# A change to a kernel

A Trainium2 kernel in raw Bass. Each change is traced through the code before it is run; then its result is given, and at the end why.

## The inputs

From the reference program:

~~~python
D_MODEL = 1024
BATCH = 1
SEQ = 512
DEPTH = 1
DEC_BATCH = 1
DEC_SEQ = 256
PAST_LEN = 128
N_META = 16
HEAD_DIM = 64
N_HEADS = 8
N_KV = 2
GROUP = N_HEADS // N_KV
ATTN_WIDTH = N_HEADS * HEAD_DIM
KV_WIDTH = N_KV * HEAD_DIM
WINDOW = 128
BLOCK = 128
ROPE_THETA = 10000.0
HY_WIDTH = D_MODEL // 2
HY_ORDER = 2
HY_PROJ = (HY_ORDER + 1) * HY_WIDTH
SHORT_CONV = 3
FILT_EMB = 33
FILT_BANDS = (FILT_EMB - 1) // 2
FILT_HIDDEN = 64
FILT_OUT = 2 * HY_ORDER * HY_WIDTH
DECAY_TARGET = 1e-2
FAST_DECAY_PCT = 0.3
SLOW_DECAY_PCT = 1.5
N_EXPERTS = 16
CAPACITY_FACTOR = 2
D_EXPERT = 2048
EPS = 1e-6
IN_COLS = ATTN_WIDTH + 2 * KV_WIDTH + HY_PROJ + 2 * D_MODEL
SPLITS = [ATTN_WIDTH, ATTN_WIDTH + KV_WIDTH, ATTN_WIDTH + 2 * KV_WIDTH,
          ATTN_WIDTH + 2 * KV_WIDTH + HY_PROJ, ATTN_WIDTH + 2 * KV_WIDTH + HY_PROJ + D_MODEL]
kernel_name = 'hybrid_swa_hyena_ec_moe_encoder'
F32 = jnp.float32
~~~

## The kernel

This version passes the check below. Parts that the changes do not touch are left out, as marked.

~~~python
import math
from contextlib import ExitStack
import numpy as np
import concourse.bass as bass
from concourse import mybir
F32 = mybir.dt.float32
F32R = mybir.dt.float32r
U32 = mybir.dt.uint32
ALU = mybir.AluOpType
ACT = mybir.ActivationFunctionType
AX = mybir.AxisListType
P = 128
BANK = 512
D = 1024
KT = D // P
N_META = 16
SEQS = (512, 256)
LENS = tuple(s + N_META for s in SEQS)
# ... lines 19 to 21 left out
TOK_TILES = [(t, min(P, T - t)) for t in range(0, T, P)]
HEAD_DIM = 64
# ... lines 24 to 29 left out
HYW = D // 2
# ... lines 31 to 40 left out
SLOTS = sum(CAPS)
EPS = 1e-6
# ... lines 43 to 158 left out
class Semaphores:
# ... lines 160 to 165 left out
    def end_stage(self):
        self.nc.clear_and_free_semaphores(self.held)
        self.nc.all_engine_barrier()
        self.held = []
def linked(eng, sem):
    n = [0]
    def link(ins):
        n[0] += 1
        ins.then_inc(sem, 1)
        eng.wait_ge(sem, n[0])
# ... lines 176 to 218 left out
def sum_weights(nc, g, j):
    both = g.wraw[:, :, j * P:(j + 1) * P].rearrange("k (r o) c -> k r o c", r=2)
    dst = g.wsum[:, :, :].rearrange("k (r o) c -> k r o c", r=2)
    nc.gpsimd.tensor_tensor(dst[:, 0, :, :], both[:, 0, :, :], both[:, 1, :, :], ALU.add)
    nc.gpsimd.tensor_tensor(dst[:, 1, :, :], both[:, 0, :, :], both[:, 1, :, :], ALU.subtract).then_inc(g.w_sum, 1)
def hyena_buffers(g):
    sb, sem = g.sb, g.nc.alloc_semaphore
# ... lines 226 to 281 left out
    g.ahead_in, g.back_in = [sem(f"hy_ahead{s}") for s in range(2)], [sem(f"hy_back{s}") for s in range(2)]
    g.dec_in = [sem(f"hy_dec_in{k}") for k in range(3)]
    g.vx_in = [sem(f"hy_vx_{x}{k}") for x in ("long", "short") for k in range(2)]
    g.w_pad, g.wo_hi, g.wo_lo, g.f_hi, g.f_lo, g.pads = [sem(f"hy_{x}") for x in ("wout_pad", "wout_hi", "wout_lo", "feat_hi", "feat_lo", "pads")]
# ... lines 286 to 288 left out
def load_decay(sp, g, i):
    s, j = UNITS[TURNS[i][0]]
    d, done = g.decay[i % 3], g.dec_in[i % 3]
    c = slice(j * P, (j + 1) * P)
# ... lines 293 to 304 left out
def stage_mix(g):
    nc, io, S = g.nc, g.io, g.sem
# ... lines 307 to 324 left out
    gain = sb("mix_gain", [P, D])
    h = [sb("tokens", [P, D]) for _ in range(2)]
    n = [sb("normed", [P, D]) for _ in range(2)]
    junk = sb("squares", [P, D])
# ... lines 329 to 350 left out
    h += [sb("tokens", [P, D]) for _ in range(2)]
# ... lines 352 to 362 left out
    (tok_in, tok_in2, tok_in3, tok_in4, table_set, const_in, rows_in, w_in0, w_in1, w_in2, squared, meaned, rooted, normed, n_turned, hi_out, lo_out,
     w_hi, w_lo, prod, taken, conv_out, uc_store0, uc_store1, rope_own,
     rope_sin_done, plain, roped, v_own, pads, taps_turned, taps_out, rope_tab, v_turned, v_out) = S(
# ... lines 366 to 368 left out
    filt_in, filt_mm, filt_own, filt_sine = S("filt_in filt_mm filt_own filt_sine")
    gain_in, ones_set, gain_out, first_hi, first_lo = S("gain_in ones_set gain_out first_w_hi first_w_lo")
    one_more, gated = S("gate_one_more gate_inverted")
    at_in, scored, masked, prep, exped, summed, divided, turned, copied, pv, o_out, at_own = S(
# ... lines 373 to 395 left out
    def sync(sp):
# ... lines 397 to 421 left out
        sp.dma_start(gain[0:1, :], io["norm_mix_g"]).then_inc(gain_in, 16)
# ... lines 423 to 483 left out
    def tensor(pe):
# ... lines 485 to 519 left out
        def score(b, i):
# ... lines 521 to 527 left out
            r = slice(kv * HEAD_DIM, (kv + 1) * HEAD_DIM)
# ... lines 529 to 578 left out
        for b in range(2):
            last = nc.tensor.matmul(gain_rows[:, b, :], ones[:, :], gain[0:1, b * BANK:(b + 1) * BANK], start=True, stop=True)
# ... lines 581 to 604 left out
    def scalar(act):
        def take_hi(c):
# ... lines 607 to 609 left out
            act.activation(whi[c % 2][:, :, :], raw[c % 3][:, :, :], ACT.Copy).then_inc(w_hi, 1)
        def take_first_hi(sub):
            cols = slice(sub * P, (sub + 1) * P)
            act.wait_ge(w_in[0], 64)
            act.activation(whi[0][:, :, cols], raw[0][:, :, cols], ACT.Copy).then_inc(first_hi, 1)
        def turn_out(i):
            t0, m = TOK_TILES[i]
            for b in range(2):
                act.wait_ge(n_turned, 2 * i + b + 1)
                act.activation(nhi[:, 4 * b:4 * b + 4, t0:t0 + m], turn_tile(tp[(2 * i + b) % 4])[:, :, 0:m], ACT.Copy)\
                   .then_inc(hi_out, 1)
        def sine(layer):
            act.wait_ge(filt_own, 8 * (layer + 1))
            act.activation(fa[:, :], fx[:, :], ACT.Sin).then_inc(filt_sine, 1)
            if layer == 2:
                act.wait_ge(filt_sine, 3)
                act.activation(g.feat_hl[0:H, :], fa[:, :], ACT.Copy).then_inc(g.f_hi, 1)
        def take(a, halves=(0, 1)):
# ... lines 628 to 641 left out
            for k in halves:
                act.wait_ge(prod, turn_at(a, k))
                b = acc[k]
                if kind == "hy":
                    u = upad[a % 2]
                    if k == 0:
                        last = act.activation(u[:, 1:1 + HALF], b[:, 0:HALF], ACT.Copy)
                    else:
                        act.activation(u[:, 1 + HALF:1 + LENS[0]], b[:, 0:LENS[0] - HALF], ACT.Copy)
                        last = act.activation(u[:, 2 + LENS[0]:2 + T], b[:, LENS[0] - HALF:HALF], ACT.Copy)
                elif kind == "gate":
                    if gt + 1 < len(SLOTS_BY_TILE):
                        last = act.activation(sg[gt % 2][:, k, :], b[:, 0:HALF], ACT.Exp, scale=-1.0)
                    else:
                        last = act.activation(sg[gt % 2][:, k, :], b[:, 0:HALF], ACT.Sigmoid)
                elif a == V_TILE:
                    last = act.activation(vt[:, k * HALF:(k + 1) * HALF], b[:, 0:HALF], ACT.Copy)
                else:
                    first = act.activation(qr[rp % 2][:, k, :], b[:, 0:HALF], ACT.Copy)
                    if rp == LAST_ROPED:
                        first.then_inc(plain, 1)
                    for x in range(4):
                        last = act.activation(qs[rp % 2][32 * x:32 * x + 32, k, :],
                                              b[32 * (x ^ 1):32 * (x ^ 1) + 32, 0:HALF], ACT.Copy)
                last.then_inc(taken, 1)
        def exp_head(b, hd):
# ... lines 668 to 671 left out
            act.activation(s[b % 2][0:lq, hd, 0:nk], s[b % 2][0:lq, hd, 0:nk], ACT.Exp, bias=k[0:lq, 2, hd:hd + 1],
                           scale=HEAD_DIM ** -0.5, accum_out=k[0:lq, 4, hd:hd + 1])
            if hd == N_HEADS - 1:
                act.activation(k[0:lq, 3, :], k[0:lq, 3, :], ACT.Exp).then_inc(exped, 1)
        def divide(b):
            lq, nk = BLOCKS[b][1], BLOCKS[b][3]
            act.wait_ge(summed, b + 1)
            for hd in range(N_HEADS):
                last = act.activation(s[b % 2][0:lq, hd, 0:nk], s[b % 2][0:lq, hd, 0:nk], ACT.Copy,
                                      scale=small[b % 2][0:lq, 5, hd:hd + 1])
            last.then_inc(divided, 1)
        def copy_probs(b, i):
# ... lines 684 to 689 left out
            act.activation(pt[u % 4][0:m, :, 0:lq], tr[u % 3][0:m, :].rearrange("p (j q) -> p j q", j=GROUP)[:, :, 0:lq],
                           ACT.Copy).then_inc(copied, 1)
        act.wait_ge(table_set, 1)
        act.activation(table[:, :], table[:, :], ACT.Sqrt).then_inc(table_set, 1)
# ... lines 694 to 700 left out
        def root_of(i):
            m = TOK_TILES[i][1]
            act.wait_ge(meaned, i + 1)
            act.activation(ss[0:m, ntok + i:ntok + i + 1], ss[0:m, i:i + 1], ACT.Sqrt).then_inc(rooted, 1)
# ... lines 705 to 737 left out
        for gt, (slot, b) in enumerate(SLOTS_BY_TILE):
# ... lines 739 to 756 left out
            if gt in WOUT_AT:
# ... lines 758 to 762 left out
                act.activation(g.wtaps[j][0][0:H, :], both, ACT.Copy).then_inc(g.wo_hi, 1)
                act.activation(g.wtaps[j][0][H:P, :], both, ACT.Copy).then_inc(g.wo_hi, 1)
        take(FIRST_GATE + len(SLOTS_BY_TILE) - 1, (1,))
    def vector(dve):
# ... lines 767 to 773 left out
        def convolve(m):
# ... lines 775 to 779 left out
            nc.vector.tensor_scalar(y[:, :], u[:, 0:T + 1], tap[0], tap[3], ALU.mult, ALU.add).then_inc(conv_out, 1)
            dve.wait_ge(conv_out, 3 * m + 1)
            nc.vector.scalar_tensor_tensor(part[:, :], u[:, 1:T + 2], tap[1], y[:, :], ALU.mult, ALU.add).then_inc(conv_out, 1)
            dve.wait_ge(conv_out, 3 * m + 2)
            nc.vector.scalar_tensor_tensor(y[:, :], u[:, 2:T + 3], tap[2], part[:, :], ALU.mult, ALU.add).then_inc(conv_out, 1)
        def rotate(rp):
# ... lines 786 to 790 left out
            nc.vector.tensor_tensor(qr[rp % 2][:, :, :], qr[rp % 2][:, :, :], cosT[:, :, :], ALU.mult).then_inc(rope_own, 1)
            if rp == LAST_ROPED:
                dve.wait_ge(taken, 2 * ROPED[rp] + 2)
                nc.vector.tensor_tensor(qs[rp % 2][:, :, :], qs[rp % 2][:, :, :], sinT[:, :, :], ALU.mult).then_inc(rope_sin_done, 1)
            dve.wait_ge(rope_own, rp + 1)
            dve.wait_ge(rope_sin_done, rp + 1)
            nc.vector.tensor_tensor(qk[:, at, :].rearrange("p (a c) -> p a c", a=2), qr[rp % 2][:, :, :],
                                    qs[rp % 2][:, :, :], ALU.add).then_inc(roped, 1)
        flink = linked(dve, filt_own)
        def sine_argument(layer):
            dve.wait_ge(filt_mm, layer + 1)
            for b in range(2):
                flink(nc.vector.tensor_scalar(fx[:, b * HALF:(b + 1) * HALF], sc[b][0:H, 0:HALF], col[:, layer:layer + 1],
                                              col[:, 3:4], ALU.add, ALU.mult))
            flink(nc.vector.tensor_scalar(fk[:, :], fx[:, :], 1.0 / TWO_PI, MAGIC, ALU.mult, ALU.add))
            flink(nc.vector.tensor_scalar(fk[:, :], fk[:, :], MAGIC, None, ALU.subtract))
            flink(nc.vector.scalar_tensor_tensor(fy[:, :], fk[:, :], -c1, fx[:, :], ALU.mult, ALU.add))
            flink(nc.vector.scalar_tensor_tensor(fx[:, :], fk[:, :], -c2, fy[:, :], ALU.mult, ALU.add))
            flink(nc.vector.scalar_tensor_tensor(fy[:, :], fk[:, :], -c3, fx[:, :], ALU.mult, ALU.add))
            flink(nc.vector.tensor_scalar(fx[:, :], fy[:, :], pi, -pi, ALU.min, ALU.max))
        alink = linked(dve, at_own)
        def mask(b, heads):
# ... lines 813 to 815 left out
            for i in heads:
# ... lines 817 to 819 left out
                nc.vector.tensor_tensor_reduce(s[b % 2][0:lq, hd, 0:nk], sc[kv][0:lq, 0:nk], band[0:lq, m0:m0 + nk],
                                               1.0, NEG, ALU.add, ALU.max, small[b % 2][0:lq, 0, hd:hd + 1]).then_inc(masked, 1)
        def prepare(b):
# ... lines 823 to 825 left out
            alink(nc.vector.scalar_tensor_tensor(k[0:lq, 1, :], k[0:lq, 0, :], HEAD_DIM ** -0.5, sinks[0:lq, :], ALU.mult, ALU.max))
            alink(nc.vector.tensor_scalar(k[0:lq, 2, :], k[0:lq, 1, :], -1.0, None, ALU.mult))
            nc.vector.tensor_tensor(k[0:lq, 3, :], sinks[0:lq, :], k[0:lq, 1, :], ALU.subtract).then_inc(prep, 1)
        def denominators(b):
# ... lines 830 to 832 left out
            alink(nc.vector.tensor_tensor(k[0:lq, 1, :], k[0:lq, 4, :], k[0:lq, 3, :], ALU.add))
# ... lines 834 to 838 left out
            nc.vector.tensor_tensor(s[b % 2][0:lq, :, 0:nk], s[b % 2][0:lq, :, 0:nk],
                                    k[0:lq, 5, :].unsqueeze(2).broadcast_to([lq, N_HEADS, nk]), ALU.mult).then_inc(divided, 1)
# ... lines 841 to 851 left out
        def mean(i):
            m = TOK_TILES[i][1]
            dve.wait_ge(squared, i + 1)
            nc.vector.tensor_scalar(ss[0:m, i:i + 1], ss[0:m, i:i + 1], 1.0 / D, EPS, ALU.mult, ALU.add).then_inc(meaned, 1)
        def norm(i):
            m = TOK_TILES[i][1]
            dve.wait_ge(rooted, i + 1)
            link(nc.vector.reciprocal(ss[0:m, i:i + 1], ss[0:m, ntok + i:ntok + i + 1]))
            if i == 0:
                dve.wait_ge(gain_out, 1)
            if i >= 2:
                dve.wait_ge(n_turned, 2 * (i - 1))
            nc.vector.scalar_tensor_tensor(n[i % 2][0:m, :], h[i % NBUF][0:m, :], ss[0:m, i:i + 1],
                                           gain_rows[0:m, :, :].rearrange("p b c -> p (b c)"),
                                           ALU.mult, ALU.mult).then_inc(normed, 1)
        def take_first_lo(sub):
            cols = slice(sub * P, (sub + 1) * P)
# ... lines 869 to 872 left out
        norm(0)
        mean(1)
        norm(1)
        mean(2)
        take_lo(0)
        norm(2)
        mean(3)
        take_lo(1)
        norm(3)
# ... lines 882 to 885 left out
        norm(4)
        mean(5)
        take_first_lo(1)
        norm(5)
        take_lo(4)
        mean(6)
        norm(6)
# ... lines 893 to 915 left out
        def gate(t):
            dve.wait_ge(taken, 2 * (FIRST_GATE + t) + 2)
            nc.vector.tensor_scalar(sg[t % 2][:, :, :], sg[t % 2][:, :, :], 1.0, 1.0e38, ALU.add, ALU.min).then_inc(one_more, 1)
# ... lines 919 to 955 left out
    def gpsimd(pool):
# ... lines 957 to 962 left out
        for a, (c, kind, i, sub) in enumerate(PROJ_TILES):
# ... lines 964 to 971 left out
            if a in ROPED and a != ROPED[LAST_ROPED]:
                rp = ROPED.index(a)
                pool.wait_ge(taken, 2 * a + 2)
                nc.gpsimd.tensor_tensor(qs[rp % 2][:, :, :], qs[rp % 2][:, :, :], sinT[:, :, :], ALU.mult)\
# ... lines 976 to 1003 left out
def stage_hyena(g):
    nc, io, S = g.nc, g.io, g.sem
# ... lines 1006 to 1013 left out
    (hg, decayed, summed, h_hi, h_lo, kmm, k_out, ztm, zt_hi, zt_lo, fmm, f_mul, y_out, ytm, yt_hi, yt_lo, imm_, gate_mul, z_out) = S(
        "hy_taps_mm hy_decayed hy_taps_summed hy_taps_hi hy_taps_lo hy_spec_mm hy_spec_out hy_zt_mm hy_zt_hi hy_zt_lo hy_fwd_mm hy_fwd_mul "
        "hy_y_out hy_yt_mm hy_yt_hi hy_yt_lo hy_inv_mm hy_gate_mul hy_z_out")
    folded, late_pads = S("hy_folded hy_late_pads")
    x2_in = S("hy_x2_long0 hy_x2_long1 hy_x2_short0 hy_x2_short1")
# ... lines 1019 to 1025 left out
    before = [sum(parts[:i]) for i in range(len(TURNS) + 1)]
# ... lines 1027 to 1030 left out
    which = {u: UNITS[u][1] for u in range(len(UNITS))}
# ... lines 1032 to 1070 left out
    def gpsimd(pool):
        def table_load(tab, dst, sem):
            nc.gpsimd.dma_start(dst[:, :, :, :], io[tab].rearrange("x (t p) w -> p x t w", p=P)).then_inc(sem, 16)
# ... lines 1074 to 1079 left out
        for st in steps:
            if st[0] == "hsum":
# ... lines 1082 to 1087 left out
                nc.gpsimd.tensor_tensor(dst[0:m, 0, :, :], src[0:m, 0, :, :], src[0:m, 1, :, :], ALU.add)
                nc.gpsimd.tensor_tensor(dst[0:m, 1, :, :], src[0:m, 0, :, :], src[0:m, 1, :, :], ALU.subtract).then_inc(summed, 1)
            elif st[0] == "fold":
# ... lines 1091 to 1104 left out
                nc.gpsimd.tensor_tensor(fold[w % 2][:, 2 * k, 0:FOLD], ahead_, back_, ALU.add)
                nc.gpsimd.tensor_tensor(fold[w % 2][:, 2 * k + 1, 0:FOLD], ahead_, back_, ALU.subtract).then_inc(folded, 1)
            elif st[0] == "comb":
# ... lines 1108 to 1119 left out
                nc.gpsimd.tensor_tensor(y[:, i0:i1], B[:, 0, a:a + ni], A[:, 1, a:a + ni], ALU.add).then_inc(y_out, 1)
            elif st[0] == "unfold":
# ... lines 1122 to 1125 left out
                if o == 0:
# ... lines 1127 to 1129 left out
                    nc.gpsimd.tensor_tensor(dst[:, 0, 0:FOLD], a[:, 0, 0:FOLD], b[:, 1, 0:FOLD], ALU.add)
                    nc.gpsimd.tensor_tensor(dst[:, 1, 0:FOLD], b[:, 0, 0:FOLD], a[:, 1, 0:FOLD], ALU.add).then_inc(z_out, 1)
                else:
                    dst = x2[0][which[u] % 2]
                    nc.gpsimd.tensor_tensor(dst[:, 0:FOLD], a[:, 0, 0:FOLD], a[:, 1, 0:FOLD], ALU.add)
# ... lines 1135 to 1197 left out
    def tensor(pe):
# ... lines 1199 to 1209 left out
        for st in steps:
# ... lines 1211 to 1226 left out
            elif st[0] == "kf":
# ... lines 1228 to 1234 left out
                for c in range(2):
                    out = bank(st)[:, c, 0:f]
                    x, cols = int(s == 0 and q != c), slice((2 * q + c) * f, (2 * q + c + 1) * f)
# ... lines 1238 to 1267 left out
            elif st[0] == "fwd":
# ... lines 1269 to 1274 left out
                for c in range(2):
                    out = bank(st)[:, c, 0:f]
                    x, cols = int(s == 0 and q != c), slice((2 * q + c) * f, (2 * q + c + 1) * f)
# ... lines 1278 to 1317 left out
    def scalar(act):
        for st in steps:
            if st[0] == "hhi":
# ... lines 1321 to 1333 left out
                if t < 2:
                    act.activation(hs[i % 2][0][:, t, 0:x, :, :], src[:, 0:x, :, :], ACT.Copy).then_inc(h_hi, 1)
                else:
                    if i < 2:
                        act.wait_ge(pads, 5)
                    act.activation(hs_rest[i % 2][0:m, 0:x, :, :], src[0:m, 0:x, :, :], ACT.Copy)
                    act.activation(hs_rest[i % 2][64:64 + m, 0:x, :, :], src[0:m, 0:x, :, :], ACT.Copy).then_inc(h_hi, 1)
            elif st[0] == "kfout":
# ... lines 1342 to 1350 left out
                act.activation(dst[:, at:at + f], src[:, 0, 0:f], ACT.Identity, bias=skip)
                act.activation(dst[:, at + f:at + 2 * f], src[:, 1, 0:f], ACT.Copy).then_inc(k_out, 1)
            elif st[0] == "zhi":
# ... lines 1354 to 1362 left out
                act.activation(zt[0][:, 0:w, :], split4(src[:, 0, :])[:, 0:w, :], ACT.Copy)
                rest = split4(src[0:r, 1, :])[:, 0:PAIRS[s], :]
                act.activation(zt_rest[0:r, 0:PAIRS[s], :], rest, ACT.Copy)
                act.activation(zt_rest[64:64 + r, 0:PAIRS[s], :], rest, ACT.Copy).then_inc(zt_hi, 1)
            elif st[0] == "yhi":
# ... lines 1368 to 1376 left out
                hi = act.activation(dst, src[:, 0:b, :].rearrange("p b (k c) -> p b k c", k=4), ACT.Copy)
# ... lines 1378 to 1382 left out
                act.activation(yt_rest[0:r, 0:b, :], rest, ACT.Copy)
                act.activation(yt_rest[64:64 + r, 0:b, :], rest, ACT.Copy).then_inc(yt_hi, 1)
            if st == ("yhi", len(TURNS) - 2):
                act.wait_ge(kmm, before[len(TURNS)])
                for i in range(2):
                    act.wait_ge(g.up_w_in[i], 32 if i % 2 == 0 else 16)
                    act.activation(g.wu_hi[i][:, :, :], g.up_w[i][:, :, :], ACT.Copy).then_inc(g.wu_hi_done, 1)
    def vector(dve):
        for st in steps:
# ... lines 1392 to 1396 left out
            if st[0] == "decay":
# ... lines 1398 to 1412 left out
                nc.vector.tensor_tensor(dst[0:m, 0:r, :, :], bank(("hgen", i, t))[0:m, 0:r, 0:2 * P].rearrange("p r (q c) -> p r q c", q=2), d,
                                        ALU.mult).then_inc(decayed, 1)
# ... lines 1415 to 1433 left out
            elif st[0] == "mul":
# ... lines 1435 to 1442 left out
                for c, dst in enumerate((prodA[n % 2], prodB[n % 2])):
                    at = (2 * q + c) * f
                    last = nc.vector.tensor_tensor(dst[:, :, 0:f], zf, kf[s][:, place[i] % 2, at:at + f].unsqueeze(1).broadcast_to([P, 2, f]), ALU.mult)
# ... lines 1446 to 1459 left out
            elif st[0] == "gate":
# ... lines 1461 to 1468 left out
                if s:
# ... lines 1470 to 1475 left out
                    nc.vector.tensor_tensor(dst, ib[:, 0, 0:n], by, ALU.mult).then_inc(gate_mul, 1)
# ... lines 1477 to 1479 left out
                if o == 0:
                    dve.wait_ge(folded, 2 * folds_before[i] + 2)
                    for x in range(2):
                        last = nc.vector.tensor_tensor(gt[x][:, :, 0:FOLD], ib[:, :, 0:FOLD],
                                                       fold[w][:, 2 + x, 0:FOLD].unsqueeze(1).broadcast_to([P, 2, FOLD]), ALU.mult)
                else:
                    by = x2[0][w]
                    nc.vector.tensor_tensor(gt[0][:, :, 0:FOLD], ib[:, :, 0:FOLD], by[:, 0:FOLD].unsqueeze(1).broadcast_to([P, 2, FOLD]), ALU.mult)
                    last = nc.vector.tensor_tensor(gt[1][:, :, 0:FOLD - 2], ib[:, :, FOLD - 2:0:-1],
                                                   by[:, FOLD:n].unsqueeze(1).broadcast_to([P, 2, FOLD - 2]), ALU.mult)
# ... lines 1490 to 1492 left out
NCH = D // WCH
# ... lines 1494 to 1501 left out
def stage_route(g):
    nc, io, S = g.nc, g.io, g.sem
# ... lines 1504 to 1506 left out
    NTOK = len(TOK_TILES)
# ... lines 1508 to 1512 left out
    olo = sb("wo_lo", [P, KT, D], F32R)
# ... lines 1514 to 1518 left out
    ohi = sb("wo_hi", [P, KT, D], F32R)
    assert sb.at <= nc.sbuf_usable_end, sb.at
    sb.at = g.merge_rest_at - 4 * GROUP * WCH * 4
    h = [sb("residual_in", [P, D]) for _ in range(2)]
    hn = [sb("ffn_normed", [P, D]) for _ in range(2)]
    gain = sb("ffn_gain", [P, D])
# ... lines 1525 to 1528 left out
    ss = sb("square_sums", [P, 3, NTOK])
    rs = sb("row_scale", [P, NTOK])
    lg = sb("logits", [P, NTOK, E])
    red = sb("softmax_cols", [P, 2, NTOK])
    EE = 64 + E
    ROWS = (slice(0, E), slice(32, 32 + E), slice(64, EE))
    PART = 2 * P
    WIDE = LENS[0] - PART
    parts = sb("affinity_by_token", [P, NTOK, EE])
# ... lines 1538 to 1546 left out
    (up_in, u_hi, u_lo, sg0, sg1, upd, gd, summed, m_hi, m_lo) = S(
        "mg_up_in mg_u_hi mg_u_lo mg_sg0 mg_sg1 mg_up_done mg_gated mg_sum mg_m_hi mg_m_lo")
    wh, wl = g.wu_hi_done, g.wu_lo_done
    (o_hi, o_lo, hin0, hin1, cin, prod, h2d, sq, mean, root, scaled, hnd, st0, st1, trn, t_act, t_dve, lmm, lgd, exd, afd,
     aft, af_act, own, bd, btd, hst0, hst1, gained, slots, issued) = S(
# ... lines 1552 to 1564 left out
    def row_parts(k):
        return [slice(0, HALF), slice(HALF, T)] if k == 0 else [slice(0, T)]
    def sync(sp):
# ... lines 1568 to 1602 left out
        sp.dma_start(gain[:, :], io["norm_ffn_g"][0].partition_broadcast(P)).then_inc(cin, 16)
# ... lines 1604 to 1609 left out
        for i, (t0, m) in enumerate(TOK_TILES):
# ... lines 1611 to 1614 left out
            if i + 2 < NTOK:
                load(i + 2)
        sp.wait_ge(prod, 2 * NTOK)
        for n in range(3, RING):
            load_chunk(sp, g, n)
        for k in range(2):
            sp.wait_ge(st[k], 16 * ((NTOK + 1 - k) // 2))
            sp.wait_ge(hst[k], 16 * ((NTOK + 1 - k) // 2))
    def scalar(act):
        def weights(i):
# ... lines 1625 to 1627 left out
            act.activation(whi[i % 2][:, :, :], g.up_w[i % 4][:, :, :], ACT.Copy).then_inc(wh, 1)
        def rows(k):
            for c in row_parts(k):
                act.activation(uhi[:, k, c], up(k)[:, c], ACT.Copy).then_inc(u_hi, 1)
        def out_weights(k):
            act.wait_ge(g.w_out_in[k], 16)
            act.activation(ohi[:, k, :], raw[:, k, :], ACT.Copy).then_inc(o_hi, 1)
# ... lines 1635 to 1640 left out
        for m in range(KT):
# ... lines 1642 to 1644 left out
            for b in range(2):
# ... lines 1646 to 1648 left out
                act.activation(mhi[:, m, b * HALF:(b + 1) * HALF], banks[(2 * m + b) % 4][1][:, 0:HALF], ACT.Copy).then_inc(m_hi, 1)
                if 2 <= m < 6:
                    out_weights(2 * (m - 2) + b)
        for i, (t0, m) in enumerate(TOK_TILES):
            if i >= 2:
                act.wait_ge(st[i % 2], 16 * (i // 2))
            for b in range(2):
                act.wait_ge(h2d, 2 * i + b + 1)
                act.activation(hn[i % 2][0:m, b * BANK:(b + 1) * BANK], h[i % 2][0:m, b * BANK:(b + 1) * BANK], ACT.Square,
                               accum_out=ss[0:m, b, i:i + 1]).then_inc(sq, 1)
            act.wait_ge(mean, i + 1)
            act.activation(rs[0:m, i:i + 1], ss[0:m, 2, i:i + 1], ACT.Sqrt).then_inc(root, 1)
# ... lines 1661 to 1663 left out
            act.activation(hT[:, 0:4, 0:m], g.ps[4][:, :].rearrange("p (k t) -> p k t", k=4)[:, :, 0:m], ACT.Copy).then_inc(t_act, 1)
        act.wait_ge(own, NTOK + 4)
        act.activation(lg[:, :, :], lg[:, :, :], ACT.Exp).then_inc(exd, 1)
        act.wait_ge(aft, 1)
        act.activation(af[0][ROWS[1], 0:PART], g.ps[7][ROWS[1], PART:2 * PART], ACT.Copy).then_inc(af_act, 1)
        act.activation(af[0][ROWS[1], PART:WIDE], g.ps[6][ROWS[1], 0:WIDE - PART], ACT.Copy).then_inc(af_act, 1)
        for u in range(4):
            act.wait_ge(g.ring_in[u // 2], 16)
            act.activation(g.ew_hi[u][:, :], g.ring[u // 2][:, u % 2 * HC:(u % 2 + 1) * HC], ACT.Copy).then_inc(g.ew_hi_done, 1)
    def vector(dve):
# ... lines 1674 to 1677 left out
        for m in range(KT):
            dve.wait_ge(sgs[m % 2], 16 * (m // 2 + 1))
            for b in range(2):
# ... lines 1681 to 1687 left out
                nc.vector.tensor_tensor(ga[:, :], part[0], gate[0], ALU.mult)
                nc.vector.tensor_tensor(part[1], part[1], gate[1], ALU.mult).then_inc(gd, 1)
                dve.wait_ge(gd, u + 1)
                nc.vector.tensor_tensor(part[1], part[1], ga[:, :], ALU.add).then_inc(summed, 1)
# ... lines 1692 to 1701 left out
        nc.vector.tensor_tensor(wrg[:, :, :], wr[:, :, :], gcol[:, :].unsqueeze(2).broadcast_to([P, KT, E]), ALU.mult).then_inc(gained, 1)
        for i, (t0, m) in enumerate(TOK_TILES):
            dve.wait_ge(hin[i % 2], total[i + 1][i % 2])
            for b in range(2):
                dve.wait_ge(prod, 2 * i + b + 1)
                nc.vector.tensor_tensor(h[i % 2][0:m, b * BANK:(b + 1) * BANK], acc[i % 2][b][0:m, :],
                                        h[i % 2][0:m, b * BANK:(b + 1) * BANK], ALU.add).then_inc(h2d, 1)
            dve.wait_ge(sq, 2 * i + 2)
            link(nc.vector.tensor_tensor(ss[0:m, 2, i:i + 1], ss[0:m, 0, i:i + 1], ss[0:m, 1, i:i + 1], ALU.add))
            nc.vector.tensor_scalar(ss[0:m, 2, i:i + 1], ss[0:m, 2, i:i + 1], 1.0 / D, EPS, ALU.mult, ALU.add).then_inc(mean, 1)
# ... lines 1712 to 1714 left out
            if i < NTOK - 1:
                nc.vector.scalar_tensor_tensor(hn[i % 2][0:m, :], h[i % 2][0:m, :], rs[0:m, i:i + 1], gain[0:m, :],
                                               ALU.mult, ALU.mult).then_inc(hnd, 1)
# ... lines 1718 to 1721 left out
            if i == NTOK - 1:
                nc.vector.scalar_tensor_tensor(hn[i % 2][0:m, :], h[i % 2][0:m, :], rs[0:m, i:i + 1], gain[0:m, :],
                                               ALU.mult, ALU.mult).then_inc(hnd, 1)
            dve.wait_ge(lmm, i + 1)
            nc.vector.tensor_scalar(lg[0:m, i, :], g.ps[6][0:m, 0:E], rs[0:m, i:i + 1], None, ALU.mult).then_inc(lgd, 1)
        dve.wait_ge(lgd, NTOK)
        link(nc.vector.tensor_reduce(red[:, 0, :], lg[:, :, :], AX.X, ALU.max))
        link(nc.vector.tensor_tensor(lg[:, :, :], lg[:, :, :], red[:, 0, :].unsqueeze(2).broadcast_to([P, NTOK, E]), ALU.subtract))
        link(nc.vector.memset(by_slot[:, :, :], 0.0))
        dve.wait_ge(exd, 1)
        link(nc.vector.tensor_reduce(red[:, 0, :], lg[:, :, :], AX.X, ALU.add))
        link(nc.vector.reciprocal(red[:, 1, :], red[:, 0, :]))
        for rows, a, b in ((ROWS[0], 0, 2), (ROWS[1], 2, 5), (ROWS[2], 4, NTOK)):
            last = nc.vector.tensor_tensor(parts[:, a:b, rows], lg[:, a:b, :], red[:, 1, a:b].unsqueeze(2).broadcast_to([P, b - a, E]),
                                           ALU.mult)
# ... lines 1737 to 1739 left out
        link(nc.vector.tensor_copy(af[0][ROWS[2], 0:LENS[1]], g.ps[6][ROWS[2], LENS[0] - BANK:T - BANK]))
        dve.wait_ge(af_act, 2)
        for r in range(rounds):
            a, b = af[r % 2], af[(r + 1) % 2]
            c = slice(8 * r, 8 * r + 8)
# ... lines 1745 to 1755 left out
        nc.vector.tensor_scalar(both[ROWS[1], 1, 0:c0], ix[ROWS[1], c0 - 1::-1], float(PART), None, ALU.add).then_inc(bd, 1)
        nc.vector.tensor_scalar(both[ROWS[2], 1, c0:SLOTS], ix[ROWS[2], 0:CAPS[1]], float(STARTS[1]), None, ALU.add).then_inc(bd, 1)
# ... lines 1758 to 1765 left out
        nc.vector.tensor_tensor(g.gate_w[0:SLOTS, :], larger, lists[0][2], ALU.add)
        nc.vector.tensor_tensor(tok, lists[1][1], lists[1][2], ALU.add)
        link(nc.vector.tensor_tensor(gap, gap, first, ALU.mult))
        nc.vector.tensor_tensor(g.slot_tok[0:SLOTS, 0:E], gap, tok, ALU.add).then_inc(slots, 1)
        nc.vector.tensor_tensor(g.slot_tok[0:SLOTS, E:E + 1], gap[:, E - 1:E], tok[:, E - 1:E], ALU.add).then_inc(slots, 1)
# ... lines 1771 to 1775 left out
    def gpsimd(pool):
# ... lines 1777 to 1785 left out
        pool.wait_ge(trn, NTOK)
        pool.wait_ge(hnd, NTOK)
        for k in range(2):
            pool.wait_ge(st[k], 16 * ((NTOK + 1 - k) // 2))
            pool.wait_ge(hst[k], 16 * ((NTOK + 1 - k) // 2))
# ... lines 1791 to 1793 left out
    def tensor(pe):
        def product(i, b):
# ... lines 1796 to 1800 left out
            for k in range(KT):
# ... lines 1802 to 1806 left out
                last = three_passes(nc, acc[i % 2][b][0:m, :], mhi[:, k, t0:t0 + m], mlo[:, k, t0:t0 + m],
                                    ohi[:, k, b * BANK:(b + 1) * BANK], olo[:, k, b * BANK:(b + 1) * BANK], k == 0, k == KT - 1)
# ... lines 1809 to 1854 left out
        for i in range(1, NTOK):
# ... lines 1856 to 1859 left out
        turn(NTOK - 1)
        logits(NTOK - 1)
        pe.wait_ge(afd, 1)
        pe.wait_ge(lgd, NTOK)
# ... lines 1864 to 1872 left out
CHUNKS = 12
# ... lines 1874 to 1883 left out
def load_chunk(sp, g, n):
    e, k = divmod(n, CHUNKS)
    src = expert_chunk(g.io, e, k)
    sp.dma_start(g.ring[n % RING][:, :].rearrange("p (t f) -> p t f", t=src.shape[1]), src).then_inc(g.ring_in[n % RING], 16)
def stage_experts(g):
    nc, S = g.nc, g.sem
# ... lines 1890 to 1901 left out
    ye = sb("expert_out", [P, D])
    gain = sb("final_gain", [P, D])
    first_rows = sb("first_rows", [P, D])
    assert sb.at <= g.ew_lo_at, sb.at
    sb.at = g.ex_small
    nxt = sb("slots_next", [P, 1], U32)
    cur = sb("slots_now", [P, 1], U32)
    gcur = sb("gate_now", [P, 1])
    credit = sb("start_credits", [P, 4])
    NTOK = len(TOK_TILES)
    LAST = (E - 1) * CHUNKS
    stat = sb("final_stats", [P, 2 * NTOK + 5])
    eps = sb("epsilon", [P, 1])
    far = sb("row_past_end", [P, 2])
    near = sb("row_number", [P, 3])
    row_of = [sb("out_row", [P, 1], U32) for _ in range(2)]
    assert sb.at <= g.up_rows_at, sb.at
    def ring_part(k, i):
        return ring[k][:, i * D:(i + 1) * D]
    hf = [first_rows, ye] + [ring_part(0, i) for i in range(4)] + [ring_part(1, 0)]
    early_junk = g.pp[3][:, :, :].rearrange("p a b -> p (a b)")
# ... lines 1923 to 1928 stand in the diff
    (nxt_set, cur_set, turned, t_hi, t_lo, used, sg_done, silu_done, hid_done, y_done, scat) = S(
        "ex_next ex_cur ex_turned ex_turned_hi ex_turned_lo ex_used ex_sig ex_silu ex_hid "
        "ex_y_done ex_scattered")
# ... lines 1932 to 1938 stand in the diff
        else:
            eng.wait_ge(fin1 if i < 6 else fin2, 16)
    out_pieces = []
    for i, (t0, m) in enumerate(TOK_TILES):
        for q, y in enumerate(g.out):
            lo, hi = max(t0, STARTS[q] + N_META), min(t0 + m, STARTS[q] + LENS[q])
            if lo < hi:
                out_pieces.append((i, y[0, lo - STARTS[q] - N_META:hi - STARTS[q] - N_META, :], lo - t0, hi - t0))
    gb, ub, tb, yb = [g.ps[0], g.ps[1]], [g.ps[2], g.ps[3]], [g.ps[4], g.ps[5]], [g.ps[6], g.ps[7]]
    TURNS = [(2, "h", 0), (4, "h", 1), (6, "h", 2), (7, "x", 0), (8, "h", 3), (9, "x", 1)]
    NTURN = len(TURNS)
    TURNS_LAST = [(2, "h", 0), (4, "h", 1), (6, "h", 2), (8, "h", 3)]
    def turn_dst(kind, c, half):
        return (hT if kind == "h" else xT)[half][:, 4 * c:4 * c + 4, :]
    def turn_bank(n):
        return tb[n % 2][:, :].rearrange("p (k s) -> p k s", k=4)[:, :, 0:SLOTS]
    def sync(sp):
        sp.wait_ge(gath, 16)
        for n in range(AHEAD, E * CHUNKS):
            if n == LAST + CHUNKS - 2:
                sp.wait_ge(scat, 16 * (E - 1))
                for i in range(2):
                    sp.dma_start(hf[i][:, :], g.accS[i * P:(i + 1) * P, :]).then_inc(fin0, 16)
                ring_free(sp, 0)
                sp.dma_start(ring[0][:, :].rearrange("p (k d) -> p k d", k=4), g.accS[2 * P:6 * P, :].rearrange("(k p) d -> p k d", p=P))\
                  .then_inc(fin1, 16)
            sp.wait_ge(w_lo, 2 * (n - RING + 1))
            load_chunk(sp, g, n)
            if n == 2 * CHUNKS:
                sp.dma_start(gain[:, :], g.io["norm_final_g"].partition_broadcast(P)).then_inc(fgain, 16)
# ... lines 1969 to 1976 stand in the diff
                .then_inc(gath, 16)
        for e in range(E - 1):
            pool.wait_ge(nxt_set, e + 1)
            pool.wait_ge(turned, NTURN * e + 2)
            gather()
            pool.wait_ge(cur_set, 2 * e + 2)
            pool.wait_ge(y_done, e + 2)
            pool.indirect_dma_start(g.accS[:, :], bass.IndirectOffsetOnAxis(ap=cur[0:SLOTS, 0:1], axis=0), ye[0:SLOTS, :], None,
                                    compute_op=ALU.add).then_inc(scat, 16)
            pool.wait_ge(scat, 16 * e + 16)
# ... lines 1987 to 1992 stand in the diff
        pool.wait_ge(fo0, 1)
        pool.wait_ge(fo1, 1)
# ... lines 1995 to 2002 stand in the diff
                src = hid[0:SLOTS, k * P:(k + 1) * P] if kind == "h" else xe[0:SLOTS, (4 * c + k) * P:(4 * c + k + 1) * P]
                last = nc.tensor.transpose(tb[n % 2][:, k * P:k * P + SLOTS], src, ident[0:SLOTS, 0:SLOTS])
            last.then_inc(turned, 1)
        def body(e, last):
            for k in range(CHUNKS):
                if k == 0:
                    pe.wait_ge(t_lo, NTURN * e + 4)
                if k == 8 and last:
                    pe.wait_ge(fsq, 2)
                if k < 8 and k % 2 == 0:
                    pe.wait_ge(hid_done, 4 * e + k // 2 + 1)
                if k == 8:
                    pe.wait_ge(y_done, e + 1)
                if k >= 8:
                    pe.wait_ge(t_lo, NTURN * e + 4 + ((1, 2, 3, 4) if last else (1, 2, 3, 5))[k - 8])
                for half in range(2):
                    pe.wait_ge(w_lo, 2 * CHUNKS * e + 2 * k + half + 1)
                    hi, lo = whi[(2 * k + half) % 4], wlo[(2 * k + half) % 4]
                    if k < 8:
                        bank = (gb, ub)[k % 2][k // 2 % 2]
                        for i in range(4):
                            t = 4 * half + i
                            w = slice(i * FCH, (i + 1) * FCH)
                            end = three_passes(nc, bank[0:SLOTS, :], xT[0][:, t, :], xT[1][:, t, :], hi[:, w], lo[:, w],
                                               t == 0, t == KT - 1)
                    else:
                        final = last and k == CHUNKS - 1 and half == 1
                        for i, b in [(i, b) for b in range(2) for i in range(2)] if final else [(i, b) for i in range(2) for b in range(2)]:
                            f = 4 * (k - 8) + 2 * half + i
                            w = slice(i * D + b * BANK, i * D + (b + 1) * BANK)
                            end = three_passes(nc, yb[b][0:SLOTS, :], hT[0][:, f, :], hT[1][:, f, :], hi[:, w], lo[:, w],
                                               f == 0, f == 4 * FT - 1)
                            if final and b == 0 and i == 1:
                                end.then_inc(first_half, 1)
# ... lines 2037 to 2052 left out
    def slot_free(eng, e, k, half):
        eng.wait_ge(used, 2 * CHUNKS * e + 2 * k + half - 3)
    def scalar(act):
        def hi_of(e, k, half):
            act.wait_ge(g.ring_in[k % RING], 32 * e + 16 * (k // RING + 1))
            act.activation(whi[(2 * k + half) % 4][:, :], ring[k % RING][:, half * HC:(half + 1) * HC], ACT.Copy).then_inc(w_hi, 1)
        def turn_hi(e, n, kind, c):
            act.wait_ge(turned, NTURN * e + n + 3)
            act.activation(turn_dst(kind, c, 0), turn_bank(n), ACT.Copy).then_inc(t_hi, 1)
        def body(e, last):
            for k in range(2, CHUNKS if last else CHUNKS + 2):
# ... lines 2064 to 2079 left out
                if last and k == 9:
                    root_of(0)
                if last and k in (9, 10):
                    square(2 if k == 9 else 4)
        def square(i):
            m = TOK_TILES[i][1]
            if i == 0:
                act.wait_ge(y_done, E)
                act.wait_ge(fconst, 2)
            elif i == 2:
                ring_free(act, 1)
            if i:
                act.wait_ge(fsq, i)
            tile_in(act, i)
            act.activation((early_junk if i < 2 else junk)[0:m, :], hf[i][0:m, :], ACT.Square, accum_out=stat[0:m, i:i + 1]).then_inc(fsq, 1)
        def root_of(q):
            a, b = GROUPS[q][0], GROUPS[q][-1] + 1
            act.wait_ge(fsq, b)
            act.activation(stat[:, NTOK + a:NTOK + b], stat[:, a:b], ACT.Sqrt, bias=eps[:, :], scale=1.0 / D).then_inc(froot, 1)
        def finish():
# ... lines 2100 to 2116 stand in the diff
        with act.Fori(0, E - 1) as e:
            body(e, False)
        body(E - 1, True)
        finish()
    def vector(dve):
        def lo_of(e, k, half):
            u = (2 * k + half) % 4
            dve.wait_ge(w_hi, 2 * CHUNKS * e + 2 * k + half + 1)
            nc.vector.tensor_tensor(wlo[u][:, :], ring[k % RING][:, half * HC:(half + 1) * HC], whi[u][:, :].bitcast(F32),
                                    ALU.subtract).then_inc(w_lo, 1)
        def turn_lo(n, kind, c):
            nc.vector.tensor_tensor(turn_dst(kind, c, 1), turn_bank(n), turn_dst(kind, c, 0).bitcast(F32), ALU.subtract)\
              .then_inc(t_lo, 1)
        def body(e, last):
            dve.wait_ge(gath, 16 * e + 16)
            nc.vector.tensor_copy(nxt[0:SLOTS, :], g.slot_tok[0:SLOTS, bass.ds(e + 1, 1)]).then_inc(nxt_set, 1)
            for k in range(2, CHUNKS if last else CHUNKS + 2):
                slot_free(dve, e, k, 0)
                lo_of(e, k, 0)
                slot_free(dve, e, k, 1)
                if k % 2 and k < 10:
                    c = (k - 3) // 2
                    dve.wait_ge(sg_done, 4 * e + c + 1)
                    nc.vector.tensor_tensor(silu[0:SLOTS, :], gb[c % 2][0:SLOTS, :], sig[0:SLOTS, :], ALU.mult).then_inc(silu_done, 1)
                    dve.wait_ge(silu_done, 4 * e + c + 2)
                    dve.wait_ge(turned, NTURN * e + 2 + (0, 1, 2, 3)[c])
                    nc.vector.tensor_tensor(hid[0:SLOTS, :], ub[c % 2][0:SLOTS, :], silu[0:SLOTS, :], ALU.mult).then_inc(hid_done, 1)
                for n, (after, kind, c) in enumerate(TURNS_LAST if last else TURNS):
                    if after == k - 2:
                        dve.wait_ge(t_hi, NTURN * e + n + 3)
                        turn_lo(n, kind, c)
                if k == CHUNKS + 1:
                    dve.wait_ge(gath, 16 * e + 32)
                    nc.vector.tensor_copy(gcur[0:SLOTS, :], g.gate_w[0:SLOTS, bass.ds(e, 1)]).then_inc(cur_set, 1)
                    nc.vector.tensor_copy(cur[0:SLOTS, :], g.slot_tok[0:SLOTS, bass.ds(e, 1)]).then_inc(cur_set, 1)
                    dve.wait_ge(cur_set, 2 * e + 1)
                    for b in range(2):
# ... lines 2154 to 2159 stand in the diff
        def out_rows():
            c = slice(E, E + 1)
            nc.vector.tensor_copy(near[0:SLOTS, 0:1], g.slot_tok[0:SLOTS, c]).then_inc(frow, 1)
            dve.wait_ge(frow, 1)
            for q in range(2):
                first = float(STARTS[q] + N_META)
                nc.vector.tensor_scalar(far[0:SLOTS, q:q + 1], near[0:SLOTS, 0:1], first, 2.0 * T, ALU.is_lt, ALU.mult).then_inc(frow, 1)
            dve.wait_ge(frow, 3)
            for q in range(2):
# ... lines 2169 to 2187 stand in the diff
            dve.wait_ge(gath, 16 * e + 32)
            nc.vector.tensor_copy(gcur[0:SLOTS, :], g.gate_w[0:SLOTS, bass.ds(e, 1)]).then_inc(cur_set, 1)
            dve.wait_ge(cur_set, 2 * e + 1)
            ring_free(dve, 2)
            for b in range(2):
                if b == 0:
                    dve.wait_ge(first_half, 1)
                else:
                    dve.wait_ge(used, 2 * CHUNKS * E)
# ... lines 2197 to 2213 stand in the diff
        nc.vector.memset(credit[0:1, 2:3], 0.0).then_inc(y_done, 1)
        nc.vector.memset(credit[0:1, 3:4], 0.0).then_inc(t_lo, 2)
        for c in range(2):
            dve.wait_ge(t_hi, c + 1)
            turn_lo(c, "x", c)
        for half in range(2):
            lo_of(0, 1, half)
        nc.vector.memset(stat[:, :], 1.0).then_inc(fconst, 1)
        nc.vector.memset(eps[:, :], EPS).then_inc(fconst, 1)
        out_rows()
        with dve.Fori(0, E - 1) as e:
            body(e, False)
        body(E - 1, True)
        finish()
    sb.at = top
    return sync, scalar, vector, gpsimd, tensor
def encode_layer(nc, io, out):
    with ExitStack() as ctx:
        g = Ctx()
        g.nc, g.io, g.out = nc, io, out
        g.sem = Semaphores(nc)
        sb = g.sb = Map(nc)
        g.pp = [ctx.enter_context(nc.psum_tensor(f"bank{k}", [P, 2, BANK], F32)) for k in range(4)]
# ... lines 2237 to 2240 left out
        g.sigS = scratch("gate_rows", (2 * D, T))
        g.upS = scratch("mixer_rows", (D, T))
        g.accS = scratch("residual_rows", (T, D))
        g.hnS = scratch("ffn_rows", (T, D))
# ... lines 2245 to 2278 left out
        g.w_out = sb("w_out", [P, KT, D])
# ... lines 2280 to 2287 left out
        sb.at = at + KT * D * 4
# ... lines 2289 to 2302 left out
        g.xe = sb("gathered", [P, D])
# ... lines 2304 to 2330 left out
        g.sem.end_stage()
# ... lines 2332 to 2335 left out
        sb.at = top
        experts = stage_experts(g)
        with nc.Block() as block:
            @block.sync
            def _(sp):
                route[0](sp)
                experts[0](sp)
            @block.scalar
            def _(act):
                route[1](act)
                experts[1](act)
            @block.vector
            def _(dve):
                route[2](dve)
                experts[2](dve)
            @block.gpsimd
            def _(pool):
                route[3](pool)
                experts[3](pool)
            @block.tensor
# ... lines 2356 to 2362 stand in the diff
        "w_exp_up", "w_exp_down", "norm_final_g"]
_OUTS = [(1, SEQS[0], D), (1, SEQS[1], D)]
def kernel(**inputs):
    import concourse.bacc as _bacc
    from concourse.bass_utils import run_bass_kernel_spmd as _run
    nc = _bacc.Bacc("TRN2", target_bir_lowering=False, num_devices=1)
    arrays = {f"in_{name}": np.ascontiguousarray(inputs[name]) for name in _INS}
    arrays.update({f"in_{name}": a for name, a in shape_tables().items()})
    io = {name[3:]: nc.dram_tensor(name, a.shape, mybir.dt.from_np(a.dtype), kind="ExternalInput").ap()
          for name, a in arrays.items()}
    out = [nc.dram_tensor(f"out_{i}", shape, F32, kind="ExternalOutput").ap() for i, shape in enumerate(_OUTS)]
    encode_layer(nc, io, out)
    r = _run(nc, [arrays], core_ids=[0])
    return tuple(r.results[0][f"out_{i}"] for i in range(len(_OUTS)))
~~~

## The check

Each version is built for the chip and then run in the instruction-level simulator with its race detector on. The run must end, and the outputs must be finite and agree with the reference within bounds. A version can fail by a data race, a semaphore race, a deadlock, NaN or inf, wrong values, a read of memory that it has not written, or a refusal by the build. The simulator fills memory that was never written with NaN and refuses most reads of bytes that still belong to an earlier tile. The race detector takes semaphore waits and drains, with what follows from them, as order. Queue order serves between TensorE's matmuls and transposes, except in the row-tile case below; on another engine it does not order a compute instruction's write after an earlier compute instruction's read, whatever the distance. It also counts as data races, when nothing orders them, two engines on one PSUM bank and 32-partition quadrant, reads included; two matmuls from different row tiles of one tiling mode into one bank and quadrant; and two Pool instructions in which different Q7 cores both read or both write the same 16 partitions, the cores being counted from each operand's start partition. A wait on an engine's compute instruction covers its earlier compute instructions. Most reads of SBUF or PSUM bytes last written under another tensor's name are refused, padding included.

## Change 1, to the kernel above

~~~diff
--- before.py
+++ after.py
@@ -1923,6 +1923,7 @@
     junk = ring_part(1, 3)
     hrow, hgrow, orow = [ring_part(2, i) for i in range(3)]
     GROUPS = ((0, 1), (2, 3, 4, 5), (6,))
+    OUT_CUT = 608
     def ring_free(eng, k):
         eng.wait_ge(w_lo, 2 * (LAST + 6 + k + 1))
     gath = g.gath
@@ -1932,7 +1933,7 @@
     (fin0, fin1, fin2, fgain, fconst, frow, fsq, froot, frs, fdone, fout, fh, fhgr, frsq, frsum, frroot, frrs, fo0, fo1, fput) = S(
         "fi_in0 fi_in1 fi_in2 fi_gain fi_const fi_row fi_sq fi_root fi_rs fi_done fi_out fi_h fi_hgr fi_rsq fi_rsum "
         "fi_rroot fi_rrs fi_o0 fi_o1 fi_put")
-    (first_half,) = S("fi_first_half")
+    first_half, fpre, fdone_last = S("fi_first_half fi_times_gain fi_last_rows_done")
     def tile_in(eng, i):
         if i < 2:
             eng.wait_ge(fin0, 32)
@@ -1969,8 +1970,12 @@
         ring_free(sp, 1)
         sp.dma_start(hf[6][0:T - 6 * P, :], g.accS[6 * P:T, :]).then_inc(fin2, 16)
         for k, dst, lo, hi in out_pieces:
-            sp.wait_ge(fdone, k + 1)
+            if k < NTOK - 1:
+                sp.wait_ge(fdone, k + 1)
+            else:
+                sp.wait_ge(fdone_last, 1)
             sp.dma_start(dst, hf[k][lo:hi, :]).then_inc(fout, 16)
+        sp.wait_ge(fput, 32)
     def gpsimd(pool):
         def gather(src=g.hnS):
             pool.indirect_dma_start(xe[0:SLOTS, :], None, src[:, :], bass.IndirectOffsetOnAxis(ap=nxt[0:SLOTS, 0:1], axis=0))\
@@ -1987,6 +1992,11 @@
         pool.wait_ge(nxt_set, E)
         pool.wait_ge(turned, NTURN * (E - 1) + 2)
         gather(g.accS)
+        last_row = [pool.to_reg(SEQS[q] - 1) for q in range(2)]
+        pool.wait_ge(fgain, 16)
+        for i in GROUPS[1]:
+            pool.wait_ge(fsq, i + 1)
+            nc.gpsimd.tensor_tensor(hf[i][:, :], hf[i][:, :], gain[:, :], ALU.mult).then_inc(fpre, 1)
         pool.wait_ge(gath, 16 * (E + 1))
         pool.wait_ge(frow, 5)
         pool.wait_ge(fout, 16 * len(out_pieces))
@@ -1995,8 +2005,7 @@
         for q, y in enumerate(g.out):
             own = slice(0, CAPS[0] + q * CAPS[1])
             pool.indirect_dma_start(y[0, :, :], bass.IndirectOffsetOnAxis(ap=row_of[q][own, 0:1], axis=0), orow[own, :], None,
-                                    bounds_check=SEQS[q] - 1, oob_is_err=False).then_inc(fput, 16)
-        pool.wait_ge(fput, 32)
+                                    bounds_check=last_row[q], oob_is_err=False).then_inc(fput, 16)
     def tensor(pe):
         def turn(kind, c, n):
             for k in range(4):
@@ -2100,17 +2109,22 @@
             root_of(1)
             square(6)
             root_of(2)
+            act.wait_ge(frs, 2)
+            for i in GROUPS[1]:
+                act.wait_ge(fpre, i - 1)
+                act.activation(hf[i][:, :], hf[i][:, :], ACT.Copy, scale=stat[:, NTOK + i:NTOK + i + 1]).then_inc(fdone, 1)
             c = 2 * NTOK
             for b in range(2):
                 act.wait_ge(fh, b + 1)
                 act.activation(junk[0:SLOTS, b * BANK:(b + 1) * BANK], hrow[0:SLOTS, b * BANK:(b + 1) * BANK], ACT.Square,
                                accum_out=stat[0:SLOTS, c + b:c + b + 1]).then_inc(frsq, 1)
             act.wait_ge(frsum, 1)
-            act.activation(stat[0:SLOTS, c + 3:c + 4], stat[0:SLOTS, c + 2:c + 3], ACT.Sqrt, bias=eps[0:SLOTS, :], scale=1.0 / D)\
+            act.wait_ge(frsq, 2)
+            act.activation(stat[0:SLOTS, c + 3:c + 4], stat[0:SLOTS, c + 1:c + 2], ACT.Sqrt, bias=stat[0:SLOTS, c + 2:c + 3], scale=1.0 / D)\
                .then_inc(frroot, 1)
+            act.wait_ge(fhgr, 2)
             act.wait_ge(frrs, 1)
-            act.wait_ge(fhgr, 2)
-            act.activation(orow[0:SLOTS, BANK:D], hgrow[0:SLOTS, BANK:D], ACT.Copy, scale=stat[0:SLOTS, c + 4:c + 5]).then_inc(fo1, 1)
+            act.activation(orow[0:SLOTS, OUT_CUT:D], hgrow[0:SLOTS, OUT_CUT:D], ACT.Copy, scale=stat[0:SLOTS, c + 4:c + 5]).then_inc(fo1, 1)
         for c in range(2):
             act.wait_ge(turned, c + 1)
             act.activation(turn_dst("x", c, 0), turn_bank(c), ACT.Copy).then_inc(t_hi, 1)
@@ -2154,6 +2168,8 @@
                         end = nc.vector.tensor_scalar(ye[0:SLOTS, b * BANK:(b + 1) * BANK], yb[b][0:SLOTS, :], gcur[0:SLOTS, :],
                                                       None, ALU.mult)
                     end.then_inc(y_done, 1)
+                if last and k == CHUNKS - 1:
+                    inverse(1)
                 lo_of(e, k, 1)
                 if last and k == 10:
                     norm(0)
@@ -2169,19 +2185,20 @@
                 first = float(STARTS[q] + N_META)
                 nc.vector.scalar_tensor_tensor(row_of[q][0:SLOTS, :], near[0:SLOTS, 0:1], -first, far[0:SLOTS, q:q + 1],
                                                ALU.add, ALU.add).then_inc(frow, 1)
-        def norm(q):
+        def inverse(q):
             a, b = NTOK + GROUPS[q][0], NTOK + GROUPS[q][-1] + 1
             dve.wait_ge(froot, q + 1)
             nc.vector.reciprocal(stat[:, a:b], stat[:, a:b]).then_inc(frs, 1)
+        def norm(q):
+            inverse(q)
             dve.wait_ge(frs, q + 1)
             if q == 0:
                 dve.wait_ge(fgain, 16)
             for i in GROUPS[q]:
                 m = TOK_TILES[i][1]
                 nc.vector.scalar_tensor_tensor(hf[i][0:m, :], hf[i][0:m, :], stat[0:m, NTOK + i:NTOK + i + 1], gain[0:m, :],
-                                               ALU.mult, ALU.mult).then_inc(fdone, 1)
+                                               ALU.mult, ALU.mult).then_inc(fdone_last if i == NTOK - 1 else fdone, 1)
         def finish():
-            norm(1)
             norm(2)
             c = 2 * NTOK
             e = E - 1
@@ -2197,17 +2214,16 @@
                 w = slice(b * BANK, (b + 1) * BANK)
                 nc.vector.scalar_tensor_tensor(hrow[0:SLOTS, w], yb[b][0:SLOTS, :], gcur[0:SLOTS, :], xe[0:SLOTS, w],
                                                ALU.mult, ALU.add).then_inc(fh, 1)
-            for b in range(2):
-                w = slice(b * BANK, (b + 1) * BANK)
+                if b == 1:
+                    dve.wait_ge(frsq, 1)
+                    nc.vector.tensor_scalar(stat[0:SLOTS, c + 2:c + 3], stat[0:SLOTS, c:c + 1], 1.0 / D, EPS, ALU.mult, ALU.add).then_inc(frsum, 1)
                 dve.wait_ge(fh, b + 1)
                 nc.vector.tensor_tensor(hgrow[0:SLOTS, w], hrow[0:SLOTS, w], gain[0:SLOTS, w], ALU.mult).then_inc(fhgr, 1)
-            dve.wait_ge(frsq, 2)
-            nc.vector.tensor_tensor(stat[0:SLOTS, c + 2:c + 3], stat[0:SLOTS, c:c + 1], stat[0:SLOTS, c + 1:c + 2], ALU.add).then_inc(frsum, 1)
             dve.wait_ge(frroot, 1)
             nc.vector.reciprocal(stat[0:SLOTS, c + 4:c + 5], stat[0:SLOTS, c + 3:c + 4]).then_inc(frrs, 1)
             dve.wait_ge(frrs, 1)
-            dve.wait_ge(fhgr, 1)
-            nc.vector.tensor_scalar(orow[0:SLOTS, 0:BANK], hgrow[0:SLOTS, 0:BANK], stat[0:SLOTS, c + 4:c + 5], None, ALU.mult)\
+            dve.wait_ge(fhgr, 2)
+            nc.vector.tensor_scalar(orow[0:SLOTS, 0:OUT_CUT], hgrow[0:SLOTS, 0:OUT_CUT], stat[0:SLOTS, c + 4:c + 5], None, ALU.mult)\
               .then_inc(fo0, 1)
         nc.vector.memset(credit[0:1, 0:1], 0.0).then_inc(hid_done, 2)
         nc.vector.memset(credit[0:1, 1:2], 0.0).then_inc(silu_done, 1)
@@ -2356,7 +2372,6 @@
             def _(pe):
                 route[4](pe)
                 experts[4](pe)
-        g.sem.end_stage()
 _INS = ["x_prompt", "x_sample", "meta_tokens", "norm_mix_g", "w_in", "attn_sink", "hy_conv_w", "hy_conv_b",
         "hy_filt_w1", "hy_filt_b1", "hy_filt_w2", "hy_filt_b2", "hy_filt_w3", "hy_filt_b3", "hy_filt_freq",
         "hy_filt_wout", "hy_skip", "w_attn_up", "w_hyena_up", "w_out", "norm_ffn_g", "w_router", "w_exp_gate",
~~~

### Trace

1. The diff, hunk by hunk.
 - `OUT_CUT = 608`: a column constant.
 - Semaphores `fpre` and `fdone_last` are added beside `first_half`.
 - SP: output pieces wait on `fdone` for tiles 0 to 5 and on `fdone_last` for tile 6; `fput` is waited for at the end.
 - Pool: two registers `last_row`; four multiplies of `hf[2..5]` by `gain`, each incrementing `fpre`; the `bounds_check` operand changes; the `fput` wait leaves Pool.
 - ACT `finish`: four Copy activations on `hf[2..5]` with a scale from `stat`; Sqrt takes columns c+1 and c+2; the `orow` cut moves.
 - DVE body: `inverse(1)` at k = 11. `norm` is split, and `norm(1)` is gone.
 - DVE `finish`: `frsum` is computed inside the b loop; the cut moves.
 - The last `g.sem.end_stage()` is removed.

2. Sizes. T = 528 + 272 = 800, so `TOK_TILES` has seven tiles, the last of 32 rows, and NTOK = 7. `GROUPS[1]` is 2 to 5, all 128 rows, so `hf[i][:, :]` is in range. The width of `stat` is 19; c = 14 and c+4 = 18 fits. The `ring_in` arithmetic and `ring_free` agree with RING = 6: `ring_free(k)` waits for chunk LAST+6+k, the last one in slot k.

3. Who increments `fdone`, and can a wait be met by the wrong increment? DVE `norm(0)` gives 1 and 2. ACT gives 3 to 6 after `act.wait_ge(frs, 2)`. `frs` reaches 2 only by `inverse(1)` at k = 11, which DVE issues after `norm(0)` at k = 10. A wait on an engine's compute instruction covers its earlier compute instructions, so increments 1 and 2 precede 3. SP waits 1, 2, 3, 4, 5, 5, 6 (tile 4 has two pieces), then `fdone_last` 1 from `norm(2)`. If tile 6 had shared `fdone`, DVE and ACT would have been unordered there; the separate semaphore closes that.

4. Pool's in-place multiply. Is `hf[2]` loaded and no longer read? ACT `square(i)` runs `tile_in(act, i)`, waits for `fin1` 16, reads `hf[i]` and increments `fsq`. Pool waits `fsq, i + 1`: 3, 4, 5, 6. That covers both the load and ACT's read. `gain` comes from the SP DMA, and `pool.wait_ge(fgain, 16)` covers it. Both inputs and the output are SBUF, legal for Pool. All four instructions start at partition 0, so each Q7 core keeps its own partitions, and the four tiles are disjoint.

5. ACT's scale. `act.wait_ge(fpre, i - 1)` asks for 1, 2, 3, 4, matching Pool's four increments. `stat[:, 9:13]` is written by `root_of(1)`, inverted by DVE after `froot` 2, and read after `frs` 2. An ACTIVATE takes a per-partition scale, as the Trainium skill's page "ScalarE: Activation LUTs" states. The result is h·gain·(1/rms), the same value up to rounding. The SP DMA reads after the matching `fdone`.

6. Does `inverse(1)` inside the body close a cycle? DVE at k = 11 has issued `lo_of(e, 11, 0)` and stops for `froot` 2 before `lo_of(e, 11, 1)`. `froot` 2 comes from `root_of(1)`, the first line of ACT `finish`, which needs `fsq` 6.
 - ACT's last weight copy is step 23 of the expert. By `slot_free` it needs `used` 24e + 20, that is PE through step 19. DVE has already produced steps up to 22, so PE gets there.
 - The squares need `fin1`: SP waits `scat` 240, from the fifteen scatters of experts 0 to 14, and `ring_free(sp, 0)`, chunk LAST+6. Both are behind DVE's position.
 - SP's last load, n = 191, waits `w_lo` 2·186 = 372, also reached.
 - `turn_hi` for the last expert ends at k = 10; sigmoid work stops before k = 10.
 Lines 2064 to 2079 are left out, including where squares 3 and 5 stand; `root_of(1)` already waited `fsq` 6 at the same ACT place, so the squares precede it there. No printed ACT line before `root_of(1)` waits for step 23. The cycle does not form.

7. ACT `finish` against DVE `finish`. ACT does `square(6)` (needs `fin2`, whose `ring_free(sp, 1)` asks only for chunk LAST+7) and `root_of(2)`, then waits `frs` 2, already given. DVE `norm(2)` waits `froot` 3, issued by ACT before ACT waits on anything from `finish` on DVE. Pool reaches its multiplies after `nxt_set` 16 and `turned`, both from the bodies, and issues the gather first. It waits for nothing of DVE's `finish` before `fpre` 4. No loop.

8. The last-row statistics. DVE b = 0: `hrow` half gives `fh` 1; wait `fh` 1; `hgrow` half gives `fhgr` 1. b = 1: after `used`, `fh` 2 is issued, and then `dve.wait_ge(frsq, 1)`. ACT needs only `fh` 1 for that, so it comes. DVE writes `stat[c+2] = s0/D + EPS`. ACT waits `frsum` 1 and `frsq` 2, then computes sqrt(s1/D + s0/D + EPS). That equals the old sqrt((s0+s1)/D + EPS). The wait on `frsq` 2 orders ACT's own accumulator output before its read as an operand, the case where queue order would not be enough. The bias is a [SLOTS,1] fp32 SBUF column, legal.

9. The cut at 608. `hgrow` columns 512 to 607 are now read by DVE, and come from the second half. `dve.wait_ge(fhgr, 2)` was raised from 1 and covers them. ACT reads 608 to 1023 after `fhgr` 2 and `frrs` 1. The outputs `[0:608]` and `[608:1024]` are disjoint and together full; Pool waits `fo0` and `fo1` before the scatter.

10. ACT writes `junk` in ring slot 1 part 3, while `hf[6]` is part 0 of that slot: no overlap. The squares of `hrow` write `junk` after `square(6)`; `root_of(2)` waits `fsq` 7, which orders that write after write. Pool and ACT touch only ring slot 0 for `hf[2..5]`, whose last chunk was released by `ring_free(sp, 0)`.

11. The scatter. Pool waits `fout` 16·8 before writing the same output rows, unchanged, so SP's pieces are landed. Both scatters increment `fput`; SP waits for 32, the full total, and no partial value is used. The wait now stands after SP's last DMA, and Pool does not depend on anything later from SP.

12. `bounds_check=last_row[q]` is a register with 511 or 255 instead of the integer. Is it legal? The registers are set once on the Pool engine that issues the DMA, and nothing printed rewrites them. Whether the builder accepts a register there is not shown by a printed line; the Trainium skill does not say. A small build risk stays.

13. The removed `end_stage()` clears semaphores and puts a barrier after the last block. No later stage reuses a semaphore. Outputs are covered: `fout` by Pool, `fput` by SP; `gath` is waited for at 16·17 and `scat` at 240. Two extra semaphores are small against the 256 on the core, of which some are reserved, though the total in use cannot be formed from the printed lines.

14. Weighing. Every added access has a closing wait. The riskiest is Pool's in-place write of `hf[2..5]`, closed by `pool.wait_ge(fsq, i + 1)`, together with the early `inverse(1)`, closed by step 23 being the only work held back. What remains is the register operand and the omitted final clear. The forecast is a pass.

Verdict before the run: it passes the check (chance of passing: 84 in 100).

### Result

The version passed the check. It also gave the right result on a Trainium2 chip.

## Why change 1 passed

A near version failed with a semaphore race:

~~~text
SemaphoreRace: DVE (I-8892) increments semaphore 212:fi_done from 6 to 7 and is not ordered after SP (I-7689)'s wait for it >= 3, which can be met by Activation (I-8152) (incremented it to 3) and also by this update: on hardware the wait may pass after either.
~~~

From that version to this one:

~~~diff
--- before.py
+++ after.py
@@ -1934,5 +1934,5 @@
         "fi_in0 fi_in1 fi_in2 fi_gain fi_const fi_row fi_sq fi_root fi_rs fi_done fi_out fi_h fi_hgr fi_rsq fi_rsum "
         "fi_rroot fi_rrs fi_o0 fi_o1 fi_put")
-    first_half, fpre = S("fi_first_half fi_times_gain")
+    first_half, fpre, fdone_last = S("fi_first_half fi_times_gain fi_last_rows_done")
     def tile_in(eng, i):
         if i < 2:
@@ -1971,5 +1971,8 @@
         sp.dma_start(hf[6][0:T - 6 * P, :], g.accS[6 * P:T, :]).then_inc(fin2, 16)
         for k, dst, lo, hi in out_pieces:
-            sp.wait_ge(fdone, k + 1)
+            if k < NTOK - 1:
+                sp.wait_ge(fdone, k + 1)
+            else:
+                sp.wait_ge(fdone_last, 1)
             sp.dma_start(dst, hf[k][lo:hi, :]).then_inc(fout, 16)
         sp.wait_ge(fput, 32)
@@ -2195,5 +2198,5 @@
                 m = TOK_TILES[i][1]
                 nc.vector.scalar_tensor_tensor(hf[i][0:m, :], hf[i][0:m, :], stat[0:m, NTOK + i:NTOK + i + 1], gain[0:m, :],
-                                               ALU.mult, ALU.mult).then_inc(fdone, 1)
+                                               ALU.mult, ALU.mult).then_inc(fdone_last if i == NTOK - 1 else fdone, 1)
         def finish():
             norm(2)
@@ -2212,9 +2215,7 @@
                 nc.vector.scalar_tensor_tensor(hrow[0:SLOTS, w], yb[b][0:SLOTS, :], gcur[0:SLOTS, :], xe[0:SLOTS, w],
                                                ALU.mult, ALU.add).then_inc(fh, 1)
-                if b == 0:
+                if b == 1:
                     dve.wait_ge(frsq, 1)
                     nc.vector.tensor_scalar(stat[0:SLOTS, c + 2:c + 3], stat[0:SLOTS, c:c + 1], 1.0 / D, EPS, ALU.mult, ALU.add).then_inc(frsum, 1)
-            for b in range(2):
-                w = slice(b * BANK, (b + 1) * BANK)
                 dve.wait_ge(fh, b + 1)
                 nc.vector.tensor_tensor(hgrow[0:SLOTS, w], hrow[0:SLOTS, w], gain[0:SLOTS, w], ALU.mult).then_inc(fhgr, 1)
~~~

The riskiest place is the hand-over of finished tiles to SP. `hf[2..5]` are now finished by ACT and `hf[6]` by DVE in `norm(2)`. DVE's `inverse(1)` gives `frs` 2, which places its two `norm(0)` increments before ACT's. No wait orders `norm(2)` against ACT's four increments: it needs only `froot` 3 and `frs` 3.

The near version put all of them on `fdone`. Its message names this: DVE's increment from 6 to 7 is not ordered after SP's wait for >= 3, which ACT's increment or that update can meet. A count reached with tile 6's increment would let SP store `hf[2]` before ACT finishes it. `.then_inc(fdone_last if i == NTOK - 1 else fdone, 1)` and `sp.wait_ge(fdone_last, 1)` leave waits 3 to 6 to ACT alone. The rule, that an increment which a wait did not count but which can also meet it must be ordered after that wait or after the increments that it counted, follows from the message.

The other difference is not in the message: the near version did the `frsum` work under `b == 0` and the `hgrow` products in a second loop, while this version has the `frsum` work under `b == 1` and one loop.

The in-place work is closed by `pool.wait_ge(fsq, i + 1)`, `act.wait_ge(fpre, i - 1)` and `act.wait_ge(frs, 2)`. The same-engine read of ACT's accumulator output is closed by `act.wait_ge(frsq, 2)`.

The trace in hindsight. The forecast was right. Step 3 decided it: it named the shared-`fdone` race and the separate semaphore that removes it, as the near version's run shows. Recounted: SP waits 1, 2, 3, 4, 5, 5, 6 and then `fdone_last` 1, eight pieces; `used` 24e + 20; `w_lo` 372; `scat` 240; `gath` 16·17. Step 6 rests partly on left-out ACT lines, for the places of squares 3 and 5 and of the sigmoid work; the finished run settles that no cycle forms. Step 12 left open the register in `bounds_check`; the build accepted it, and the chip gave the right result. Step 13's doubt over the removed `end_stage()` did no harm in either run; repeated launches on one loaded program are not run.

To carry over. When part of a tile loop moves to a second engine, list every increment of the completion semaphore and check that each wait's value can be reached only by the intended ones; if an increment that a wait does not count is ordered neither after that wait nor after the increments that it counts, look for a separate semaphore.
